# Differential attention and mLSTM, routed experts, then a second attention layer

A Trainium2 kernel in Tile, and a series of changes to it. Each change is traced through the code, then its result is given.

The first phase projects the normalised input, runs differential attention and mLSTM heads as interleaved Python generators, and adds the output projection into `x1`. The expert phase routes each token, then walks 16 expert pairs in 8 groups, with an `overflow` loop under `tc.If` after the first group. Expert weights arrive as 192 chunks on the sync queue, 12 per pair, in a ring of 11 SBUF slots with one buffer per tag; `load_chunks` writes a load once the slot's previous chunk has been used in the code, and `ple_rows` borrows three ring slots. Matmuls write four PSUM tags, `mm`, `sc`, `pt` and `po`, with 3, 2, 2 and 1 banks. Tile dependencies and slot releases order the engines, and a second attention and feed-forward layer then reuses the slots through `FR`.

## The inputs

The reference program's inputs, by name, type and shape:

~~~text
x: float32 [1, 512, 1024]
norm1_w: float32 [1, 1024]
w_in: float32 [1, 1024, 3592]
b_igate: float32 [1, 4]
b_fgate: float32 [1, 4]
conv_w: float32 [1, 4, 1024]
conv_b: float32 [1, 1024]
m_norm_w: float32 [1, 128]
q_norm_w: float32 [1, 64]
k_norm_w: float32 [1, 64]
lambda_q1: float32 [1, 64]
lambda_k1: float32 [1, 64]
lambda_q2: float32 [1, 64]
lambda_k2: float32 [1, 64]
a_norm_w: float32 [1, 128]
w_out: float32 [1, 1024, 1024]
norm2_w: float32 [1, 1024]
w_group: float32 [1, 1024, 4]
b_group: float32 [1, 4]
w_expert: float32 [1, 1024, 32]
b_expert: float32 [1, 32]
w_gate: float32 [1, 32, 1024, 512]
w_up: float32 [1, 32, 1024, 512]
w_down: float32 [1, 32, 512, 1024]
p_2: float32 [1, 1, 512, 256]
w_in_2: float32 [1, 1024, 1280]
w_pool_2: float32 [1, 4, 128, 128]
pool_scale_2: float32 [1, 512]
attn_sinks_2: float32 [1, 8]
w_out_2: float32 [1, 1024, 1024]
ln1_g_2: float32 [1, 1024]
ln1_b_2: float32 [1, 1024]
w_ff1_2: float32 [1, 1024, 4096]
w_ff2_2: float32 [1, 4096, 1024]
ln2_g_2: float32 [1, 1024]
ln2_b_2: float32 [1, 1024]
w_ple_2: float32 [1, 256, 1024]
w_ple_gate_2: float32 [1, 1024, 1024]
b_ple_gate_2: float32 [1, 1024]
~~~

## The kernel

This version passes the check below. Parts that the changes do not touch are left out, as marked.

~~~python
import math
from contextlib import ExitStack
import concourse.bass as bass
import concourse.tile as tile
from concourse import mybir
from concourse._compat import with_exitstack
F32 = mybir.dt.float32
F32R = mybir.dt.float32r
I32 = mybir.dt.int32
U32 = mybir.dt.uint32
AF = mybir.ActivationFunctionType
ALU = mybir.AluOpType
AX = mybir.AxisListType
PSUM = bass.MemoryType.PSUM
S, D = 512, 1024
NT = 4
EPS = 1e-6
BIG = 1e30
WB = 2112
LAMBDA_INIT = 0.8 - 0.6 * math.exp(0.0)
@with_exitstack
def hybrid_moe_block(ctx: ExitStack, tc: tile.TileContext, A, out):
    nc = tc.nc
    V, P, T, G = nc.vector, nc.scalar, nc.tensor, nc.gpsimd
    def bcast(ap, n, offset=0):
        return bass.AP(tensor=ap.tensor, offset=ap.offset + offset, ap=[[0, 128], [1, n]])
    const = ctx.enter_context(tc.tile_pool(name="const", bufs=1))
    small = ctx.enter_context(tc.tile_pool(name="small", bufs=4))
    big = ctx.enter_context(tc.tile_pool(name="big", bufs=3))
    psp = ctx.enter_context(tc.tile_pool(name="psp", bufs=2, space=PSUM))
    slots = ctx.enter_context(tc.tile_pool(name="slots", bufs=1, side="right"))
    NSLOT = 11
    RO = (10, 0, 1, 2, 4, 3, 5, 6, 7, 8, 9)
    def slot(i, dt=F32):
        return slots.tile([128, WB], dt, name=f"slot{i}", tag=f"s{i}")
    cur = {"raw": (0, 1), "hi": (2, 3), "lo": (4, 5), "n": 0}
    NPS = {"mm": 3, "sc": 2, "pt": 2, "po": 1}
    def bank(tag, shape=(128, 512)):
        return psp.tile(list(shape), F32, name=f"ps_{tag}", tag=tag, bufs=NPS[tag])
    def big_tile(shape, dt, name):
        return big.tile(shape, dt, name=name, tag="b16", bufs=3)
    def wload(parts, nk, n):
        raw = slot(cur["raw"][cur["n"] % 2])
        rv = raw[:, :nk * n].rearrange("p (k n) -> p k n", k=nk)
        o = 0
        for src, c, *ks in parts:
            if ks:
                nc.sync.dma_start(rv[:, ks[0]:ks[1]], src)
            else:
                nc.sync.dma_start(rv[:, :, o:o + c], src)
                o += c
        return rv
    def wsplit(rv, nk, n):
        hi = slot(cur["hi"][cur["n"] % 2], F32R)
        lo = slot(cur["lo"][cur["n"] % 2], F32R)
# ... lines 56 to 62 left out
        return hv, lv
    def wblock(parts, nk=8, n=256):
        return wsplit(wload(parts, nk, n), nk, n)
    def mm3(ps, lh, ll, rh, rl, first=True, last=True):
        seq = list(zip(lh, rh)) + list(zip(lh, rl)) + list(zip(ll, rh))
        for i, (a, b) in enumerate(seq):
            T.matmul(ps, a, b, start=first and i == 0, stop=last and i == len(seq) - 1)
    def rsqrt(dst, xh, n):
        t = small.tile([128, n], I32, name=f"rsi{n}")
        V.tensor_scalar(t, xh.bitcast(I32), 1, None, op0=ALU.logical_shift_right)
        y = small.tile([128, n], F32, name=f"rsy{n}")
        V.tensor_scalar(y.bitcast(I32), t, -1.0, 1593268703.0, op0=ALU.mult, op1=ALU.add)
        a = small.tile([128, n], F32, name=f"rsa{n}")
        for it in range(3):
            if n == 1:
                V.scalar_tensor_tensor(a, y, xh, y, op0=ALU.mult, op1=ALU.mult)
            else:
                V.tensor_tensor(a, y, y, op=ALU.mult)
                V.tensor_tensor(a, a, xh, op=ALU.mult)
            V.scalar_tensor_tensor(dst if it == 2 else y, a, 1.5, y, op0=ALU.subtract, op1=ALU.mult, reverse0=True)
    def run_all(*gens):
        gens = [iter(g) for g in gens]
        while gens:
            gens = [g for g in gens if next(g, StopIteration) is not StopIteration]
    x_in = A["x"].rearrange("o (t p) d -> p (o t) d", p=128)
    w_in = A["w_in"].rearrange("o (k p) n -> p (o k) n", p=128)
    es1 = ExitStack()
    pA = es1.enter_context(tc.tile_pool(name="pA", bufs=1))
    esx = ExitStack()
    px = esx.enter_context(tc.tile_pool(name="px", bufs=2))
    xts = []
    n1row = px.tile([128, D], F32, name="n1row", bufs=1)
    for t in range(NT):
        xt = px.tile([128, D], F32, name="xt", bufs=4)
        nc.sync.dma_start(xt, x_in[:, t])
        xts.append(xt)
        if t == 0:
            nc.scalar.dma_start(n1row, bcast(A["norm1_w"], D))
    def wi(c0, n):
        return [(w_in[:, :, c0:c0 + n], n)]
    C_MV, C_MO, C_G, C_AQ, C_AK, C_AV = 1024, 1536, 2048, 2056, 2568, 3080
    jp = const.tile([128, 128], I32)
    G.iota(jp, pattern=[[1, 128]], base=0, channel_multiplier=-1)
    ident = const.tile([128, 128], F32)
    V.tensor_scalar(ident, jp, 0.0, None, op0=ALU.is_equal)
    hTh = big_tile([128, 8, S], F32R, "hTh")
    hTl = big_tile([128, 8, S], F32R, "hTl")
    avt = big_tile([128, 2, NT, 512], F32, "avt")
    av, tsg = avt[:, 0], avt[:, 1]
    def half_ms(ss, n, eps):
        ms = small.tile([128, 1], F32, name="ms")
        V.tensor_scalar(ms, ss, 0.5 / n, 0.5 * eps, op0=ALU.mult, op1=ALU.add)
        return ms
    def turn(src, t, dh, dl, nch=8, c0=0):
        for j in range(0, nch, 4):
            pt = bank("pt", (128, 4, 128))
# ... lines 119 to 123 left out
    for t in range(NT):
        xn = px.tile([128, D], F32, name="xn")
        ss = small.tile([128, 1], F32, name="ss")
        P.activation(xn, xts[t], AF.Square, accum_out=ss)
        rs = small.tile([128, 1], F32, name="rs")
# ... lines 129 to 134 left out
    wk = es1.enter_context(tc.tile_pool(name="wk", bufs=2, reuse_waits="tile"))
    tri_incl = pA.tile([128, 128], F32)
    V.tensor_scalar(tri_incl, jp, 0.0, None, op0=ALU.is_ge)
    tri_strict = const.tile([128, 128], F32)
    V.tensor_scalar(tri_strict, jp, 0.0, None, op0=ALU.is_gt)
    ones = const.tile([128, 128], F32)
    V.memset(ones, 1.0)
    maskadd = pA.tile([128, 128], F32)
    V.tensor_scalar(maskadd, jp, 0.0, -BIG, op0=ALU.is_lt, op1=ALU.mult)
    NR = 56
    vrow = pA.tile([NR, 128], F32)
    VC = {}
# ... lines 147 to 157 left out
    cols = const.tile([128, NR], F32)
    def col(nm, i=0):
        c = VC[nm] + i
        return cols[:, c:c + 1]
    lam4 = pA.tile([128, 4, 64], F32)
    for i, nm in enumerate(("lambda_q1", "lambda_k1", "lambda_q2", "lambda_k2")):
        G.dma_start(lam4[:, i], bcast(A[nm], 64))
    gb = pA.tile([128, 8], F32)
    G.dma_start(gb[:, 0:4], bcast(A["b_igate"], 4))
    G.dma_start(gb[:, 4:8], bcast(A["b_fgate"], 4))
    mnw = pA.tile([128, 128], F32)
    G.dma_start(mnw, bcast(A["m_norm_w"], 128))
    anw = pA.tile([128, 128], F32)
    G.dma_start(anw, bcast(A["a_norm_w"], 128))
    pc0 = bank("pt")
    T.transpose(pc0[:, :r], vrow[:r], ident[:r, :r])
    V.tensor_copy(cols[:, :r], pc0[:, :r])
    neglam = const.tile([128, 1], F32)
    le = small.tile([128, 2], F32, name="le")
    lj = small.tile([128, 64], F32, name="lj")
    for i in range(2):
        V.scalar_tensor_tensor(lj, lam4[:, 2 * i], 1.0, lam4[:, 2 * i + 1], op0=ALU.mult, op1=ALU.mult,
                               accum_out=le[:, i:i + 1])
    lx = small.tile([128, 2], F32, name="lx")
    P.activation(lx, le, AF.Exp)
    V.scalar_tensor_tensor(neglam, lx[:, 1:2], LAMBDA_INIT, lx[:, 0:1], op0=ALU.subtract, op1=ALU.subtract)
    wqk = const.tile([128, 1], F32)
    V.scalar_tensor_tensor(wqk, col("q_norm_w"), 0.125, col("k_norm_w"), op0=ALU.mult, op1=ALU.mult)
    V.tensor_scalar(anw, anw, 1.0 - LAMBDA_INIT, None, op0=ALU.mult)
    def tok_proj(w, t, ncol, c0=0):
        hi, lo = w
        ps = bank("mm")
        ts = slice(t * 128, (t + 1) * 128)
        mm3(ps[:, :ncol], [hTh[:, k, ts] for k in range(8)], [hTl[:, k, ts] for k in range(8)],
            [hi[:, k, c0:c0 + ncol] for k in range(8)], [lo[:, k, c0:c0 + ncol] for k in range(8)])
        return ps
    def feat_proj(w, c0):
        hi, lo = w
        ps = bank("mm")
        mm3(ps, [hi[:, k, c0:c0 + 128] for k in range(8)], [lo[:, k, c0:c0 + 128] for k in range(8)],
            [hTh[:, k] for k in range(8)], [hTl[:, k] for k in range(8)])
        return ps
    mv1 = slot(10)[:, :NT * 4 * 129].rearrange("p (t h d) -> p t h d", t=NT, h=4)
    gpre = pA.tile([128, NT, 8], F32)
    V.memset(mv1[:, :, :, 128:129], 1.0)
# ... lines 203 to 205 left out
    def qk_slab(hd, i):
        if hd not in qks:
            qks[hd] = slot(6 + hd)
        return qks[hd][:, i * S:(i + 1) * S]
    def hm_slab(chunk, i):
        pr = (chunk // 2 + 2) % 4
        if pr not in hms:
            hms[pr] = slot(6 + pr, F32R)
        j = 2 * (chunk % 2) + i
        return hms[pr][:, j * S:(j + 1) * S]
    def qk_units(c0, b, is_k, blk=None):
        blk = blk or wblock(wi(c0 + 256 * b, 256))
        qn = []
        for t in range(NT):
            ps = tok_proj(blk, t, 256)
            sq = wk.tile([128, 256], F32, name="sq")
            P.activation(sq, ps[:, :256], AF.Square)
            q = wk.tile([128, 4, 64], F32, name="qn", bufs=5)
            P.activation(q, ps[:, :256].rearrange("p (g d) -> p g d", g=4), AF.Copy)
            ss = small.tile([128, 4], F32, name="qss")
            V.tensor_reduce(ss, sq.rearrange("p (g d) -> p g d", g=4), axis=AX.X, op=ALU.add)
            ms = small.tile([128, 4], F32, name="qms")
            V.tensor_scalar(ms, ss, 0.5 / 64, 0.5 * EPS, op0=ALU.mult, op1=ALU.add)
            rs = small.tile([128, 4], F32, name="qrs")
            rsqrt(rs, ms, 4)
            G.tensor_tensor(q, q, rs[:, :, None].to_broadcast([128, 4, 64]), op=ALU.mult)
            qn.append(q)
            yield
        for h in range(2):
            hd = 2 * b + h
            pt = bank("pt", (128, 4, 128))
            for t in range(NT):
                T.transpose(pt[:, t], qn[t][:, 2 * h:2 * h + 2].rearrange("p g d -> p (g d)"), ident)
            ptf = pt.rearrange("p a b -> p (a b)")
            if is_k:
                for c in range(2):
                    o = qk_slab(hd, 1 + c)
                    cs, zs = slice(c * 64, c * 64 + 64), slice((1 - c) * 64, (1 - c) * 64 + 64)
                    G.memset(o[zs], 0.0)
                    P.activation(o[cs], ptf[cs], AF.Copy, scale=wqk[cs])
                    akT[hd, c] = o
            else:
                aqT[hd] = qk_slab(hd, 0)
                P.activation(aqT[hd], ptf, AF.Copy)
        yield
    def copy_units(c0, b, dst):
        blk = wblock(wi(c0 + 256 * b, 256))
        for t in range(NT):
            ps = tok_proj(blk, t, 256)
            dst(t, b, ps[:, :256])
            yield
    def av_dst(t, b, ps):
        P.activation(av[:, t, 256 * b:256 * b + 256], ps, AF.Copy)
    def mv_dst(t, b, ps):
        P.activation(mv1[:, t, 2 * b:2 * b + 2, :128], ps.rearrange("p (h d) -> p h d", h=2), AF.Copy)
    def mo_units(b):
        n = 256 if b == 0 else 264
        blk = wblock(wi(C_MO + 256 * b, n), n=n)
        for t in range(NT):
            ps = tok_proj(blk, t, n)
            th = wk.tile([128, 256], F32, name="sq")
# ... lines 267 to 271 left out
    def diff_units(h):
        po = bank("po", (128, NT, 128))
        r0s = small.tile([128, NT], F32, name="r0s")
        for t in range(NT):
            L = (t + 1) * 128
            ts = slice(t * 128, t * 128 + 128)
            nm = small.tile([128, 2], F32, name="nm")
            sm = small.tile([128, 2], F32, name="sm")
            p = []
            for c in range(2):
                sc = bank("sc")
                V.memset(sc[0:64, L - 64:L], -BIG)
                T.matmul(sc[:, :L - 64], aqT[h][:, ts], akT[h, c][:, :L - 64], start=True, stop=True)
                T.matmul(sc[64:128, L - 64:L], aqT[h][:, t * 128 + 64:t * 128 + 128], akT[h, c][:, L - 64:L],
                         start=True, stop=True, skip_group_check=True)
                V.tensor_reduce(nm[:, c:c + 1], sc[:, :L], axis=AX.X, op=ALU.max, negate=True)
                pc = wk.tile([128, S], F32, name=f"p{c}")
                P.activation(pc[:, :L], sc[:, :L], AF.Exp, bias=nm[:, c:c + 1], accum_out=sm[:, c:c + 1])
                p.append(pc)
            yield
            rr = small.tile([128, 2], F32, name="rr")
            V.reciprocal(rr, sm)
            V.tensor_copy(r0s[:, t:t + 1], rr[:, 0:1])
            cc = small.tile([128, 1], F32, name="cc")
            V.tensor_scalar(cc, sm[:, 0:1], rr[:, 1:2], neglam, op0=ALU.mult, op1=ALU.mult)
            V.scalar_tensor_tensor(p[0][:, :L], p[1][:, :L], cc, p[0][:, :L], op0=ALU.mult, op1=ALU.add)
            pt = bank("pt", (128, 4, 128))
            for j in range(t + 1):
                T.transpose(pt[:, j], p[0][:, j * 128:(j + 1) * 128], ident)
            aT = wk.tile([128, 4, 128], F32, name="aT")
            P.activation(aT[:, :t + 1], pt[:, :t + 1], AF.Copy)
            for j in range(t + 1):
                T.matmul(po[:, t], aT[:, j], av[:, j, h * 128:(h + 1) * 128], start=j == 0, stop=j == t)
        o = wk.tile([128, NT, 128], F32, name="oh")
        V.tensor_tensor(o, po, r0s[:, :, None].to_broadcast([128, NT, 128]), op=ALU.mult)
        yield
        norm_turn(o, anw, EPS, 4 + h)
        yield
    def norm_turn(o, wrow, eps, chunk):
        sq = wk.tile([128, NT, 128], F32, name="nsq", bufs=1)
        P.activation(sq, o, AF.Square)
        ss = small.tile([128, NT], F32, name="qss")
        V.tensor_reduce(ss, sq, axis=AX.X, op=ALU.add)
        ms = small.tile([128, NT], F32, name="qms")
        V.tensor_scalar(ms, ss, 0.5 / 128, 0.5 * eps, op0=ALU.mult, op1=ALU.add)
        rs = small.tile([128, NT], F32, name="qrs")
        rsqrt(rs, ms, NT)
        pt = bank("pt", (128, 4, 128))
        for t in range(NT):
            V.scalar_tensor_tensor(o[:, t], o[:, t], rs[:, t:t + 1], wrow, op0=ALU.mult, op1=ALU.mult)
            T.transpose(pt[:, t], o[:, t], ident)
        ptf = pt.rearrange("p a b -> p (a b)")
        hmTh[chunk] = hm_slab(chunk, 0)
        hmTl[chunk] = hm_slab(chunk, 1)
        P.activation(hmTh[chunk], ptf, AF.Copy)
        V.tensor_tensor(hmTl[chunk], ptf, hmTh[chunk].bitcast(F32), op=ALU.subtract)
    gcol = pA.tile([128, NT, 4], F32)
    em = pA.tile([128, NT, 4], F32)
    mrow_d = tc.dram_tile([4, S], F32, name="mrow_d")
    def gates():
        gi = gpre[:, :, 0:4]
        gf = gpre[:, :, 4:8]
        gt = pA.tile([128, 6, NT, 4], F32, name="gt")
# ... lines 335 to 348 left out
        grow = wk.tile([4, S], F32, name="p0")
        V.tensor_copy(grow, pg)
        Mrow = wk.tile([4, S], F32, name="p1")
# ... lines 352 to 359 left out
    def mlstm_proj_units(h):
        blk = wblock([(w_in[:, :, h * 128:(h + 1) * 128], 128), (w_in[:, :, 512 + h * 128:512 + (h + 1) * 128], 128)])
        for i in range(2):
            ps = feat_proj(blk, 128 * i)
            ch = 4 * i + h
            y = wk.tile([128, S], F32, name=f"mqk{i}", bufs=2)
            P.activation(y, ps, AF.Identity, bias=col("conv_b", ch), scale=col("conv_w", 3 * 8 + ch))
            for j in (2, 1, 0):
                d = 3 - j
                V.scalar_tensor_tensor(y[:, d:], ps[:, :S - d], col("conv_w", j * 8 + ch), y[:, d:],
                                       op0=ALU.mult, op1=ALU.add)
            th = wk.tile([128, S], F32, name="cth", bufs=1)
            P.activation(th, y, AF.Tanh, scale=0.5)
            V.scalar_tensor_tensor(y, th, 1.0, y, op0=ALU.add, op1=ALU.mult)
            mqk[h, i] = y
            yield
    def mlstm_units(h):
        q, k = mqk[h, 0], mqk[h, 1]
        MB = wk.tile([128, S], F32, name="MB", bufs=2)
        nc.sync.dma_start(MB, bass.AP(tensor=mrow_d.tensor, offset=mrow_d.offset + h * S, ap=[[0, 128], [1, S]]))
        V.tensor_scalar(MB, MB, -1.0, None, op0=ALU.mult)
        dm = wk.tile([128, 4, 128], F32, name="dm", bufs=1)
        V.tensor_tensor(dm, MB.rearrange("p (a b) -> p a b", a=4),
                        maskadd[:, None, :].to_broadcast([128, 4, 128]), op=ALU.add)
        PT = []
        for j in range(NT):
            n = S - 128 * j
            d = wk.tile([128, n], F32, name=f"D{j}", bufs=1)
            P.activation(d[:, :128], dm[:, j], AF.Exp, bias=gcol[:, j, h:h + 1])
            if n > 128:
                P.activation(d[:, 128:], MB[:, 128 * (j + 1):], AF.Exp, bias=gcol[:, j, h:h + 1])
            ps = bank("sc")
            T.matmul(ps[:, :n], k[:, 128 * j:128 * (j + 1)], q[:, 128 * j:], start=True, stop=True)
            V.scalar_tensor_tensor(d, ps[:, :n], 0.25 * 128.0 ** -0.5, d, op0=ALU.mult, op1=ALU.mult)
            PT.append(d)
            yield
        o = wk.tile([128, NT, 128], F32, name="oh")
        for t in range(NT):
            pn = bank("pt", (128, 129))
            for j in range(t + 1):
                T.matmul(pn, PT[j][:, (t - j) * 128:(t - j + 1) * 128], mv1[:, j, h], start=j == 0, stop=j == t)
            da = small.tile([128, 1], F32, name="da")
            V.tensor_scalar(da, pn[:, 128:129], -1.0, em[:, t, h:h + 1], op0=ALU.mult, op1=ALU.max)
            V.tensor_scalar(da, pn[:, 128:129], da, None, op0=ALU.max)
            rd = small.tile([128, 1], F32, name="rd")
            V.reciprocal(rd, da)
            V.scalar_tensor_tensor(o[:, t], pn[:, :128], rd, tsg[:, t, h * 128:(h + 1) * 128],
                                   op0=ALU.mult, op1=ALU.mult)
            if t % 2:
                yield
        norm_turn(o, mnw, 4 * EPS, h)
        yield
    run_all(qk_units(C_AQ, 0, False, blk0))
    run_all(qk_units(C_AK, 0, True))
    run_all(copy_units(C_AV, 0, av_dst))
    run_all(diff_units(0), qk_units(C_AQ, 1, False))
    run_all(diff_units(1), qk_units(C_AK, 1, True))
    run_all(copy_units(C_AV, 1, av_dst))
    run_all(diff_units(2), mo_units(1))
    gates()
    run_all(diff_units(3), mo_units(0))
    run_all(copy_units(C_MV, 0, mv_dst))
    run_all(copy_units(C_MV, 1, mv_dst))
    run_all(mlstm_proj_units(0))
    run_all(mlstm_units(0), mlstm_proj_units(1))
    run_all(mlstm_units(1), mlstm_proj_units(2))
    w_out = A["w_out"].rearrange("o (k p) n -> p (o k) n", p=128)
    x1 = big_tile([128, NT, D], F32, "x1")
    def wo_tile(w, ws, ks, t, c0, n):
        ps = bank("mm")
        ts = slice(t * 128, (t + 1) * 128)
        mm3(ps[:, :n], [hmTh[k][:, ts] for k in ks], [hmTl[k][:, ts] for k in ks],
            [w[0][:, i, ws:ws + n] for i in range(len(ks))], [w[1][:, i, ws:ws + n] for i in range(len(ks))])
        xs = x1[:, t, c0:c0 + n]
        V.tensor_tensor(xs, ps[:, :n], xs, op=ALU.add)
    def woA_units():
        for b in range(4):
            w = wblock([(w_out[:, 4:8, 256 * b:256 * b + 256], 256, 0, 4), (w_out[:, 0:2, 256 * b:256 * b + 256], 256, 4, 6)],
                       nk=6, n=256)
            for t in range(NT):
                wo_tile(w, 0, (4, 5, 6, 7, 0, 1), t, 256 * b, 256)
                yield
    run_all(mlstm_units(2), mlstm_proj_units(3))
    nc.sync.dma_start(x1, x_in)
    run_all(mlstm_units(3), woA_units())
    woB = wblock([(w_out[:, 2:4], D)], nk=2, n=D)
    es1.close()
    wg_d = A["w_gate"].rearrange("o e (k p) n -> (o e) p k n", p=128)
    wu_d = A["w_up"].rearrange("o e (k p) n -> (o e) p k n", p=128)
    wd_d = A["w_down"].rearrange("o e (k p) n -> (o e) p k n", p=128)
    chunk_src = []
    for pr in range(16):
        for src in (wg_d, wu_d):
            for kh in range(2):
                for e in (2 * pr, 2 * pr + 1):
                    chunk_src.append(src[e, :, 4 * kh:4 * kh + 4, :])
        for nh in range(2):
            for e in (2 * pr, 2 * pr + 1):
                chunk_src.append(wd_d[e, :, :, 512 * nh:512 * nh + 512])
    chunks = []
    ring = []
    G_PLE = 4
    cap = [24 * G_PLE + NSLOT - 3]
    def next_slot(what, dt=F32):
        ring.append(what)
        return slot(RO[(len(ring) - 1) % NSLOT], dt)
    def load_chunks(at):
        while len(chunks) < min(cap[0], len(chunk_src)) and (len(ring) < NSLOT or ring[-NSLOT] < at):
            c = next_slot(len(chunks))[:, :2048].rearrange("p (k n) -> p k n", k=4)
            nc.sync.dma_start(c, chunk_src[len(chunks)])
            chunks.append(c)
    es_rt = ExitStack()
    prt = es_rt.enter_context(tc.tile_pool(name="prt", bufs=1, reuse_waits="tile"))
    es2 = ExitStack()
    pR = es2.enter_context(tc.tile_pool(name="pR", bufs=2, reuse_waits="tile"))
    wr = prt.tile([128, 8, 36], F32, name="wr")
    G.dma_start(wr[:, :, 0:4], A["w_group"].rearrange("o (k p) n -> p (o k) n", p=128))
    G.dma_start(wr[:, :, 4:36], A["w_expert"].rearrange("o (k p) n -> p (o k) n", p=128))
    rb = prt.tile([128, 36], F32, name="rb")
    G.dma_start(rb[:, 0:4], bcast(A["b_group"], 4))
    G.dma_start(rb[:, 4:36], bcast(A["b_expert"], 32))
    pin = prt.tile([128, NT, 256], F32, name="pin")
    G.dma_start(pin, A["p_2"].rearrange("a b (t p) c -> p (a b t) c", p=128))
    praw = prt.tile([128, 2, D], F32, name="praw")
    G.dma_start(praw, A["w_ple_2"].rearrange("o (k p) n -> p (o k) n", p=128))
    for k in range(8):
        V.tensor_scalar(wr[:, k], wr[:, k], col("norm2_w", k), None, op0=ALU.mult)
    ioti = pR.tile([128, 256], I32, name="ioti", bufs=1)
    G.iota(ioti, pattern=[[1, 256]], base=0, channel_multiplier=0)
    io256 = prt.tile([128, 256], F32, name="io256")
    G.tensor_copy(io256, ioti)
    iogi = pR.tile([128, 4, 8], I32, name="iogi", bufs=1)
    G.iota(iogi, pattern=[[1, 4], [0, 8]], base=0, channel_multiplier=0)
    iog = prt.tile([128, 32], F32, name="iog")
    G.tensor_copy(iog, iogi.rearrange("p a b -> p (a b)"))
    lg = prt.tile([128, NT, 40], F32, name="lg")
    G.memset(lg, -3.0e38)
    g8 = prt.tile([128, NT, 8], F32, name="g8")
    e8 = prt.tile([128, NT, 8], F32, name="e8")
    ef = prt.tile([128, NT, 2], F32, name="ef")
    oh = prt.tile([128, NT, 2, 32], F32, name="oh_e")
    tot = prt.tile([128, NT, 32], F32, name="tot")
    rk = prt.tile([128, NT, 2], F32, name="rk")
    slotn = prt.tile([128, NT, 2], F32, name="slotn")
    wt = prt.tile([128, NT, 2], F32, name="wt")
    h2h = big_tile([128, NT, D], F32R, "h2h")
    h2l = big_tile([128, NT, D], F32R, "h2l")
    def one_hot(oh_, sl, t, n):
        o = prt.tile([128, 256], F32, name="o1", bufs=2)
        V.tensor_scalar(o[:, :n], io256[:, :n], sl[:, t, 0:1], None, op0=ALU.is_equal)
        V.scalar_tensor_tensor(oh_[:, t, :n], io256[:, :n], sl[:, t, 1:2], o[:, :n], op0=ALU.is_equal, op1=ALU.add)
    def group_hot():
        return prt.tile([128, NT, 256], F32R, name="ohp", bufs=1)
    def route_tile(t):
        xr = x1[:, t]
        s2 = small.tile([128, 2], F32, name="s2")
        for j in range(2):
            sq = pR.tile([128, 512], F32, name="sq2")
            P.activation(sq, xr[:, 512 * j:512 * j + 512], AF.Square, accum_out=s2[:, j:j + 1])
        hT = pR.tile([128, 8, 128], F32, name="h2T")
# ... lines 520 to 524 left out
        ss = small.tile([128, 1], F32, name="ss")
        V.tensor_tensor(ss, s2[:, 0:1], s2[:, 1:2], op=ALU.add)
        rs = small.tile([128, 1], F32, name="rs")
# ... lines 528 to 534 left out
        gix = small.tile([128, 8], U32, name="gix")
        V.max_index(gix, g8[:, t], lg[:, t, 0:8])
        gf_ = small.tile([128, 1], F32, name="gixf")
        V.tensor_copy(gf_, gix[:, 0:1])
        el = small.tile([128, 32], F32, name="el")
# ... lines 540 to 542 left out
        eix = small.tile([128, 8], U32, name="eix")
# ... lines 544 to 551 left out
        oj = small.tile([128, 2, 32], F32, name="oj")
        V.tensor_tensor(oj, oh[:, t], pc[:, None, :].to_broadcast([128, 2, 32]), op=ALU.mult)
        V.tensor_reduce(rk[:, t], oj, axis=AX.X, op=ALU.add)
        far = small.tile([128, 2], F32, name="far")
        V.tensor_scalar(far, rk[:, t], 64.0, -65536.0, op0=ALU.is_ge, op1=ALU.mult)
        near = small.tile([128, 2], F32, name="near")
        V.scalar_tensor_tensor(near, ef[:, t], 64.0, rk[:, t], op0=ALU.mult, op1=ALU.add)
        V.tensor_tensor(slotn[:, t], near, far, op=ALU.add)
        one_hot(hot0, slotn, t, 256)
        P.activation(h2h[:, t], xr, AF.Copy, scale=rs)
        if t < NT - 1:
            h2 = pR.tile([128, D], F32, name="h2", bufs=1)
            P.activation(h2, xr, AF.Copy, scale=rs)
            G.tensor_tensor(h2l[:, t], h2, h2h.bitcast(F32)[:, t], op=ALU.subtract)
        else:
            for j in (0, 512):
                V.scalar_tensor_tensor(h2l[:, t, j:j + 512], xr[:, j:j + 512], rs, h2h.bitcast(F32)[:, t, j:j + 512],
                                       op0=ALU.mult, op1=ALU.subtract)
    hot0 = group_hot()
    load_chunks(0)
    for t in range(NT):
        wo_tile(woB, 0, (2, 3), t, 0, 512)
        wo_tile(woB, 512, (2, 3), t, 512, 512)
        route_tile(t)
    es2.close()
    es3 = ExitStack()
    mp = es3.enter_context(tc.tile_pool(name="mp", bufs=2, reuse_waits="tile"))
    def evict_x(xT, j, ps, nb, n):
        if (j // nb) % 2:
            w = cols[:, VC["norm2_w"] + j:VC["norm2_w"] + j + nb, None]
            V.tensor_tensor(xT[:, j:j + nb, :n], ps, w.to_broadcast([128, nb, n]), op=ALU.mult)
        else:
            for c in range(nb):
                P.activation(xT[:, j + c, :n], ps[:, c], AF.Copy, scale=col("norm2_w", j + c))
    def dispatch(oh_, n, by_tile=False):
        xT = mp.tile([128, 8, 256], F32, name="xT", bufs=1)
        nb = 512 // n
        def part(ps, j, c, t):
            ds_ = slice((j + c) * 128, (j + c) * 128 + 128)
            for i, hh in enumerate((h2h, h2l)):
                T.matmul(ps[:, c], hh[:, t, ds_], oh_[:, t, :n],
                         start=i == 0 and t == 0 and (c == 0 or not by_tile), stop=i == 1 and t == NT - 1,
                         skip_group_check=by_tile)
        if by_tile:
            pss = [bank(b, (128, nb, n)) for b in ("mm", "mm", "mm", "po")]
            for t in range(NT):
                for j in range(4):
                    for c in range(nb):
                        part(pss[j], nb * j, c, t)
            for j in range(4):
                evict_x(xT, nb * j, pss[j], nb, n)
            return xT
        for j in range(0, 8, nb):
            ps = bank("pt", (128, nb, n))
            for c in range(nb):
                for t in range(NT):
                    part(ps, j, c, t)
            evict_x(xT, j, ps, nb, n)
        return xT
    def turn_hot(oh_, c0, n):
        pt = bank("pt", (128, NT, 128))
        for t in range(NT):
            T.transpose(pt[:n, t], oh_.bitcast(F32)[:, t, c0:c0 + n], ident)
        oT = mp.tile([128, NT, 128], F32R, name="oT", bufs=2)
        P.activation(oT[:n], pt[:n], AF.Copy)
        return oT
    def expert_rows(xT, c0, n, hot, wsrc):
        ne = n // 64
        gu = []
        for m in range(2):
            ps = bank("mm")
            for kh in range(2):
                for k in range(4):
                    for e in range(ne):
                        T.matmul(ps[64 * e:64 * e + 64], xT[:, 4 * kh + k, c0 + 64 * e:c0 + 64 * e + 64],
                                 wsrc(m, kh, e, k),
                                 start=kh == 0 and k == 0, stop=kh == 1 and k == 3, skip_group_check=True)
            gu.append(ps)
        oT, ws = hot()
        sl = mp.tile([128, 512], F32, name="sl", bufs=1)
        P.activation(sl[:n], gu[0][:n], AF.Silu)
        V.tensor_tensor(sl[:n], sl[:n], gu[1][:n], op=ALU.mult)
        pt = bank("pt", (128, 4, 128))
        for c in range(4):
            T.transpose(pt[:, c, :n], sl[:n, c * 128:(c + 1) * 128], ident[:n, :n])
        hT = mp.tile([128, 4, 128], F32, name="hT", bufs=1)
        P.activation(hT[:, :, :n], pt[:, :, :n], AF.Copy)
        for nh in range(2):
            ps = bank("mm")
            for k in range(4):
                for e in range(ne):
                    T.matmul(ps[64 * e:64 * e + 64], hT[:, k, 64 * e:64 * e + 64], wsrc(2, nh, e, k),
                             start=k == 0, stop=k == 3, skip_group_check=True)
            yh = mp.tile([128, 512], F32R, name="yh", bufs=2)
            yl = mp.tile([128, 512], F32R, name="yl", bufs=2)
            P.activation(yh[:n], ps[:n], AF.Copy, scale=ws[:n])
            V.scalar_tensor_tensor(yl[:n], ps[:n], ws[:n], yh.bitcast(F32)[:n], op0=ALU.mult, op1=ALU.subtract)
            for t in range(NT):
                pc = bank("sc")
                T.matmul(pc, oT[:n, t], yh[:n], start=True, stop=False)
                T.matmul(pc, oT[:n, t], yl[:n], start=False, stop=True)
                xs = x1[:, t, 512 * nh:512 * nh + 512]
                V.tensor_tensor(xs, pc, xs, op=ALU.add)
    xT = dispatch(hot0, 256, by_tile=True)
    gw = prt.tile([128, NT, 8], F32, name="gw")
    for t in range(NT):
        V.tensor_scalar(gw[:, t, 0:1], g8[:, t, 0:1], -1.0, None, op0=ALU.mult)
        P.activation(gw[:, t, 4:8], lg[:, t, 0:4], AF.Exp, bias=gw[:, t, 0:1], accum_out=gw[:, t, 1:2])
    V.tensor_tensor(gw[:, :, 2:3], e8[:, :, 1:2], e8[:, :, 0:1], op=ALU.subtract)
    P.activation(gw[:, :, 2:3], gw[:, :, 2:3], AF.Exp)
    V.scalar_tensor_tensor(gw[:, :, 3:4], gw[:, :, 2:3], 1.0, gw[:, :, 1:2], op0=ALU.add, op1=ALU.mult)
    V.reciprocal(wt[:, :, 0:1], gw[:, :, 3:4])
    V.tensor_tensor(wt[:, :, 1:2], wt[:, :, 0:1], gw[:, :, 2:3], op=ALU.mult)
    wd = prt.tile([128, NT, 2, 32], F32, name="wd")
    V.tensor_tensor(wd, oh, wt[:, :, :, None].to_broadcast([128, NT, 2, 32]), op=ALU.mult)
    V.tensor_tensor(wd[:, :, 0], wd[:, :, 0], wd[:, :, 1], op=ALU.add)
    wds = prt.tile([128, NT, 32, 2], F32R, name="wds")
    V.tensor_copy(wds[:, :, :, 0], wd[:, :, 0])
    V.tensor_tensor(wds[:, :, :, 1], wd[:, :, 0], wds.bitcast(F32)[:, :, :, 0], op=ALU.subtract)
    def slot_weights(oh_, c0, pr):
        pw = bank("po", (128, 4))
        for t in range(NT):
            T.matmul(pw, oh_[:, t, c0:c0 + 128], wds[:, t, 2 * pr:2 * pr + 2].rearrange("p e i -> p (e i)"),
                     start=t == 0, stop=t == NT - 1)
        ws = mp.tile([128, 1], F32, name="ws", bufs=3)
        for e in range(2):
            V.tensor_reduce(ws[64 * e:64 * e + 64], pw[64 * e:64 * e + 64, 2 * e:2 * e + 2], axis=AX.X, op=ALU.add)
        return ws
    def overflow():
# ... lines 681 to 683 left out
        novi = prt.tile([128, 32], I32, name="novi")
        V.tensor_scalar(novi, pcn, 1.0, -1.0, op0=ALU.max, op1=ALU.add)
        V.tensor_scalar(novi, novi, 6, None, op0=ALU.logical_shift_right)
        nov = prt.tile([128, 32], F32, name="nov")
        V.tensor_copy(nov, novi)
        oincl = prt.tile([128, 32], F32, name="oincl")
        V.tensor_tensor_scan(oincl, nov, nov, 0.0, op0=ALU.add, op1=ALU.bypass)
        obase = prt.tile([128, 32], F32, name="obase")
        V.tensor_tensor(obase, oincl, nov, op=ALU.subtract)
        novt = prt.tile([1, 1], I32, name="novt")
        V.tensor_copy(novt, oincl[0:1, 31:32])
        n_over = nc.values_load(novt[0:1, 0:1], min_val=0, max_val=15)
        with tc.If(n_over > 0):
            rki = prt.tile([128, NT, 2], I32, name="rki")
            V.tensor_copy(rki, rk)
            rqi = prt.tile([128, 2, NT, 2], I32, name="rqi")
            V.tensor_scalar(rqi[:, 0], rki, 6, None, op0=ALU.logical_shift_right)
            V.tensor_scalar(rqi[:, 1], rki, 63, None, op0=ALU.bitwise_and)
            rq = prt.tile([128, 2, NT, 2], F32, name="rq")
            V.tensor_copy(rq, rqi)
            osl = prt.tile([128, NT, 2], F32, name="osl")
            for t in range(NT):
                oj = small.tile([128, 2, 32], F32, name="oj")
                V.tensor_tensor(oj, oh[:, t], obase[:, None, :].to_broadcast([128, 2, 32]), op=ALU.mult)
                b0 = small.tile([128, 2], F32, name="ob0")
                V.tensor_reduce(b0, oj, axis=AX.X, op=ALU.add)
                q0 = small.tile([128, 2], F32, name="q0")
# ... lines 711 to 715 left out
            ce = prt.tile([1, 16, 32], F32, name="oce")
            V.tensor_tensor(ce, io256[0:1, :16, None].to_broadcast([1, 16, 32]),
                            oincl[0:1, None, :].to_broadcast([1, 16, 32]), op=ALU.is_ge)
            oe = prt.tile([1, 16], F32, name="oe")
            V.tensor_reduce(oe, ce, axis=AX.X, op=ALU.add)
            oei = prt.tile([1, 16], I32, name="oei")
# ... lines 722 to 725 left out
            with tc.For_i(0, n_over, 1) as i:
                ei = prt.tile([1, 1], I32, name="lei")
# ... lines 728 to 731 left out
                for t in range(NT):
                    one_hot(oh_, osl, t, 64)
                    for c in range(2):
                        o = prt.tile([128, 256], F32, name="o1", bufs=2)
                        V.tensor_scalar(o[:, :64], io256[:, :64], osl[:, t, c:c + 1], None, op0=ALU.is_equal)
                        T.matmul(pw[:64, 0:1], o[:, :64], wt[:, t, c:c + 1], start=t == 0 and c == 0,
                                 stop=t == NT - 1 and c == 1)
                ws = mp.tile([128, 1], F32, name="ws", bufs=3)
                V.tensor_copy(ws[:64], pw[:64, 0:1])
                xT = dispatch(oh_, 64)
                oT = turn_hot(oh_, 0, 64)
                def wsrc(m, half, e, k):
                    w = mp.tile([128, 512], F32, name="lw", bufs=2)
                    src = (wg_d, wu_d, wd_d)[m][bass.ds(ev, 1)].rearrange("e p k n -> p (e k) n")
                    nc.sync.dma_start(w, src[:, 4 * half + k] if m < 2 else src[:, k, 512 * half:512 * half + 512])
                    return w
                expert_rows(xT, 0, 64, lambda: (oT, ws), wsrc)
                V.tensor_scalar(osl, osl, -64.0, None, op0=ALU.add)
    ple = tc.dram_tile([S, D], F32, name="ple")
    def ple_rows():
        cap[0] = len(chunk_src)
        wv = [next_slot(-1, F32R)[:, :2 * D].rearrange("p (k n) -> p k n", k=2) for _ in range(2)]
        P.activation(wv[0], praw, AF.Copy)
        V.tensor_tensor(wv[1], praw, wv[0].bitcast(F32), op=ALU.subtract)
        pT = next_slot(-1, F32R)[:, :4 * S].rearrange("p (i k s) -> p i k s", i=2, k=2)
        for k in range(2):
            pt = bank("pt", (128, 4, 128))
            for t in range(NT):
                T.transpose(pt[:, t], pin[:, t, k * 128:(k + 1) * 128], ident)
            ptf = pt.rearrange("p a b -> p (a b)")
            P.activation(pT[:, 0, k], ptf, AF.Copy)
            V.tensor_tensor(pT[:, 1, k], ptf, pT.bitcast(F32)[:, 0, k], op=ALU.subtract)
        for t in range(NT):
            ts = slice(t * 128, (t + 1) * 128)
            for h in range(2):
                ps = bank("mm")
                hs = slice(512 * h, 512 * h + 512)
                mm3(ps, [pT[:, 0, k, ts] for k in range(2)], [pT[:, 1, k, ts] for k in range(2)],
                    [wv[0][:, k, hs] for k in range(2)], [wv[1][:, k, hs] for k in range(2)])
                pst = mp.tile([128, 512], F32, name="pst", bufs=1)
                P.activation(pst, ps, AF.Copy, scale=0.5)
                nc.scalar.dma_start(ple[ts, hs], pst)
    for g in range(8):
        if g == G_PLE:
            ple_rows()
        if g:
            oh_ = group_hot()
            sl = small.tile([128, NT, 2], F32, name="slp")
# ... lines 780 to 784 left out
            oh_ = hot0
        for i in range(2):
            pr = 2 * g + i
            def wsrc(m, half, e, k):
                c = 12 * pr + 4 * m + 2 * half
                if e == 0 and k == 0:
                    load_chunks(c)
                return chunks[c + e][:, k]
            def hot():
                return turn_hot(oh_, 128 * i, 128), slot_weights(oh_, 128 * i, pr)
            expert_rows(xT, 128 * i, 128, hot, wsrc)
        if g == 0:
            overflow()
    es3.close()
    es_rt.close()
    FR = [RO[(len(ring) + i) % NSLOT] for i in range(NSLOT)]
    cur.update(raw=(FR[0], FR[1]), hi=(FR[2], FR[3]), lo=(FR[4], FR[5]), n=0)
    w_in2 = A["w_in_2"].rearrange("o (k p) n -> p (o k) n", p=128)
    def wi2(*spans):
        return wblock([(w_in2[:, :, a:b], b - a) for a, b in spans])
    kv = wi2((1024, 1280))
    h_h = big_tile([128, 8, S], F32R, "h_h")
    h_l = big_tile([128, 8, S], F32R, "h_l")
    def tok3(w, t, ncol, c0=0):
        hi, lo = w
        ps = bank("mm")
        ts = slice(t * 128, (t + 1) * 128)
        mm3(ps[:, :ncol], [h_h[:, k, ts] for k in range(8)], [h_l[:, k, ts] for k in range(8)],
            [hi[:, k, c0:c0 + ncol] for k in range(8)], [lo[:, k, c0:c0 + ncol] for k in range(8)])
        return ps
    def feat3(w, c0, ps=None, a=0, b=S):
        hi, lo = w
        ps = ps or bank("mm")
        mm3(ps[:, a:b], [hi[:, k, c0:c0 + 128] for k in range(8)], [lo[:, k, c0:c0 + 128] for k in range(8)],
            [h_h[:, k, a:b] for k in range(8)], [h_l[:, k, a:b] for k in range(8)])
        return ps
    def quad(i):
        return slot(i, F32R)[:, :4 * S].rearrange("p (c s) -> p c s", c=4)
    yTh = quad(FR[7]), quad(FR[8])
    yTl = quad(FR[9]), quad(FR[10])
    es6 = ExitStack()
    pa = es6.enter_context(tc.tile_pool(name="pa", bufs=2, reuse_waits="tile"))
    scr = pa.tile([128, NT, 2, 256], F32, name="sc")
# ... lines 828 to 833 left out
    V.tensor_tensor(ob, ob, ob2, op=ALU.add)
    bias = slot(FR[6])[:, :2048].rearrange("p (c g j) -> p c g j", c=4, g=2)
    for c in range(4):
        for g in range(2):
            V.scalar_tensor_tensor(bias[:, c, g], nd, 2.0 ** -(4 * g + c + 1), ob, op0=ALU.mult, op1=ALU.add)
    sink = pa.tile([128, 2, 4], F32, name="sink", bufs=1)
    nc.scalar.dma_start(sink.rearrange("p a b -> p (a b)"), bcast(A["attn_sinks_2"], 8))
    wp = pa.tile([128, 4, 128], F32, name="wp", bufs=1)
    nc.scalar.dma_start(wp, A["w_pool_2"].rearrange("o g c d -> c (o g) d"))
    cnt = pa.tile([128, 16], I32, name="cnt", bufs=1)
    G.iota(cnt, pattern=[[1, 16]], base=1, channel_multiplier=0)
    cfix = pa.tile([128, 5, 16], F32, name="cfix", bufs=1)
# ... lines 846 to 849 left out
    kT = [pa.tile([128, S], F32, name=f"kT{g}", bufs=1) for g in range(2)]
    vv = pa.tile([128, NT, 128], F32, name="vv", bufs=1)
    ya = pa.tile([128, NT, 512], F32, name="ya", bufs=1)
    pads = [pa.tile([128, 16 + S], F32, name=f"pad{i}", bufs=1) for i in range(3)]
# ... lines 854 to 857 left out
    def swa_units(c, qT):
        sc = pa.tile([128, NT, 2, 256], F32, name="sc")
        mx = small.tile([128, NT, 2], F32, name="wmx")
# ... lines 861 to 873 left out
        nm = small.tile([128, NT, 2], F32, name="wnm")
        V.tensor_scalar(nm, mx, -1.0, None, op0=ALU.mult)
        es_ = small.tile([128, NT, 2], F32, name="wes")
        V.tensor_tensor(es_, nm, sk, op=ALU.add)
        P.activation(es_, es_, AF.Exp)
        sm = small.tile([128, NT, 2], F32, name="wsm")
        po = bank("po", (128, NT, 2, 64))
        for n in range(NT):
# ... lines 882 to 884 left out
            eT = pa.tile([128, 2, 2, 128], F32, name="eT")
# ... lines 886 to 901 left out
        rr = small.tile([128, NT, 2], F32, name="wrr")
# ... lines 903 to 907 left out
    def pool_group(g, ps):
# ... lines 909 to 917 left out
        dT = pa.tile([128, S], F32, name="dT", bufs=1)
# ... lines 919 to 925 left out
    def q_units(b):
        q0 = 512 + 128 * b
        w = wi2(*[(q0 + 256 * g + 64 * c, q0 + 256 * g + 64 * c + 64) for c in range(2) for g in range(2)])
        for c in range(2):
            ps = feat3(w, 128 * c)
            qT = pa.tile([128, S], F32, name="qT")
            P.activation(qT, ps, AF.Copy)
            qTs[2 * b + c] = qT
            yield
    def u_units(b):
        w = wi2((256 * b, 256 * b + 256))
        for c in range(2):
            ps = feat3(w, 128 * c)
            pool_group(2 * b + c, ps)
            yield
# ... lines 941 to 949 left out
    ALPHA = 2.0 ** 0.25
    def wo2_block(r0, nh):
        return wblock([(w_out2[:, r0:r0 + 4, 512 * nh:512 * nh + 512], 512)], nk=4, n=512)
# ... lines 953 to 962 left out
    def wo2A_units():
        for nh in range(2):
            w = wo2_block(0, nh)
            for t in range(NT):
                wo2_tile(w, (0, 1, 2, 3), t, nh)
                yield
# ... lines 969 to 976 left out
    pv = es7.enter_context(tc.tile_pool(name="pv", bufs=2, reuse_waits="tile"))
    def row(nm):
        t = pv.tile([128, D], F32, name="row")
        nc.scalar.dma_start(t, bcast(A[nm], D))
        return t
    bst = [const.tile([128, 2, 6], F32, name=f"bst{t}") for t in range(NT)]
    def ln_stats(t, h):
        V.bn_stats(bst[t][:, h], x1[:, t, 512 * h:512 * h + 512])
    def layer_norm(t, gr, br):
        mv = small.tile([128, 2], F32, name="bmv")
        V.bn_aggr(mv, bst[t])
        ve = small.tile([128, 1], F32, name="ms")
        V.tensor_scalar(ve, mv[:, 1:2], 0.5, 0.5e-5, op0=ALU.mult, op1=ALU.add)
        rs = small.tile([128, 1], F32, name="rs")
# ... lines 991 to 1005 left out
    pf = es7.enter_context(tc.tile_pool(name="pf", bufs=2, reuse_waits="tile"))
    pv = pf
    for hf in range(2):
        qs = [pf.tile([128, 4, S], F32R, name=f"fq{i}", bufs=1) for i in range(3)] + [quad(FR[6 + i]) for i in range(5)]
        fh = [qs[2 * (i // 4)][:, i % 4] for i in range(16)]
        fl = [qs[2 * (i // 4) + 1][:, i % 4] for i in range(16)]
        def ff1_out(i, ps):
            r = pf.tile([128, S], F32, name="fr")
            P.activation(r, ps, AF.Relu)
            V.tensor_tensor(r, ps, r, op=ALU.mult)
            P.activation(fh[i], r, AF.Copy)
            V.tensor_tensor(fl[i], r, fh[i].bitcast(F32), op=ALU.subtract)
# ... lines 1018 to 1066 left out
    pv = es8.enter_context(tc.tile_pool(name="pz", bufs=2, reuse_waits="tile"))
    bg = row("b_ple_gate_2")
    pl = [pv.tile([128, D], F32, name=f"pl{t}", bufs=1) for t in range(NT)]
# ... lines 1070 to 1073 left out
    for b in range(4):
        cs = slice(256 * b, 256 * b + 256)
        w = wblock([(w_pg[:, :, cs], 256)])
        for t in range(NT):
            ps = tok3(w, t, 256)
            z = pv.tile([128, 256], F32, name="z", bufs=4)
# ... lines 1080 to 1085 left out
_INS = ["x", "norm1_w", "w_in", "b_igate", "b_fgate", "conv_w", "conv_b", "m_norm_w", "q_norm_w", "k_norm_w",
# ... lines 1087 to 1090 left out
def kernel(**inputs):
# ... lines 1092 to 1096 left out
    for name in _INS:
        a = _np.ascontiguousarray(inputs[name])
        arrays[f"in_{name}_dram"] = a
        aps[name] = nc.dram_tensor(f"in_{name}_dram", a.shape, mybir.dt.from_np(a.dtype), kind="ExternalInput").ap()
    out = nc.dram_tensor("out_0_dram", (1, S, D), F32, kind="ExternalOutput").ap()
# ... lines 1102 to 1106 left out
~~~

## The check

Each version is built for the chip and then run in the instruction-level simulator with its race detector on. The run must end, and the outputs must be finite and agree with the reference within bounds. A version can fail by a data race (a PSUM bank conflict among them), a semaphore race, a deadlock, NaN or inf, wrong values, a read of memory that it has not written, or a refusal by the build. The simulator fills memory that was never written with NaN and refuses most reads of bytes that still belong to an earlier tile. Tile gives a tile its slot at its first write; tiles of one tag take their slots in the order in which the code first writes them, while other ready work may be reordered; a deadlock over slots is found when the kernel is built.

## Change 1, to the kernel above

~~~diff
--- before.py
+++ after.py
@@ -458,8 +458,8 @@
                 chunk_src.append(wd_d[e, :, :, 512 * nh:512 * nh + 512])
     chunks = []
     ring = []
-    G_PLE = 4
-    cap = [24 * G_PLE + NSLOT - 3]
+    P_PLE = 11
+    cap = [12 * P_PLE + NSLOT - 3]
     def next_slot(what, dt=F32):
         ring.append(what)
         return slot(RO[(len(ring) - 1) % NSLOT], dt)
@@ -615,6 +615,7 @@
         oT = mp.tile([128, NT, 128], F32R, name="oT", bufs=2)
         P.activation(oT[:n], pt[:n], AF.Copy)
         return oT
+    fill = [iter(())]
     def expert_rows(xT, c0, n, hot, wsrc):
         ne = n // 64
         gu = []
@@ -627,6 +628,7 @@
                                  wsrc(m, kh, e, k),
                                  start=kh == 0 and k == 0, stop=kh == 1 and k == 3, skip_group_check=True)
             gu.append(ps)
+            next(fill[0], None)
         oT, ws = hot()
         sl = mp.tile([128, 512], F32, name="sl", bufs=1)
         P.activation(sl[:n], gu[0][:n], AF.Silu)
@@ -652,6 +654,7 @@
                 T.matmul(pc, oT[:n, t], yl[:n], start=False, stop=True)
                 xs = x1[:, t, 512 * nh:512 * nh + 512]
                 V.tensor_tensor(xs, pc, xs, op=ALU.add)
+            next(fill[0], None)
     xT = dispatch(hot0, 256, by_tile=True)
     gw = prt.tile([128, NT, 8], F32, name="gw")
     for t in range(NT):
@@ -761,6 +764,7 @@
             ptf = pt.rearrange("p a b -> p (a b)")
             P.activation(pT[:, 0, k], ptf, AF.Copy)
             V.tensor_tensor(pT[:, 1, k], ptf, pT.bitcast(F32)[:, 0, k], op=ALU.subtract)
+        yield
         for t in range(NT):
             ts = slice(t * 128, (t + 1) * 128)
             for h in range(2):
@@ -771,9 +775,8 @@
                 pst = mp.tile([128, 512], F32, name="pst", bufs=1)
                 P.activation(pst, ps, AF.Copy, scale=0.5)
                 nc.scalar.dma_start(ple[ts, hs], pst)
+                yield
     for g in range(8):
-        if g == G_PLE:
-            ple_rows()
         if g:
             oh_ = group_hot()
             sl = small.tile([128, NT, 2], F32, name="slp")
@@ -785,6 +788,8 @@
             oh_ = hot0
         for i in range(2):
             pr = 2 * g + i
+            if pr == P_PLE:
+                fill[0] = ple_rows()
             def wsrc(m, half, e, k):
                 c = 12 * pr + 4 * m + 2 * half
                 if e == 0 and k == 0:
~~~

The change turns `ple_rows` into a generator that `expert_rows` advances through `fill`, starting inside pair 11. Two things are to be checked: whether the slots that `next_slot` takes at the first advance hold only chunks already consumed, and whether `wv` and `pT` keep their slots until the last `ple_rows` matmul without a chunk load that earlier expert matmuls need waiting on them.

`cap` is 12·11 + 11 − 3 = 140, so chunks 0 to 139 are loaded when pair 11 begins, and pairs 0 to 10 have used 0 to 131. The first advance follows the `m = 0` matmuls of pair 11. There `next_slot` takes the slots of chunks 129, 130 and 131, which are slots 7, 8 and 9. All three are consumed, so the first place holds.

Each `expert_rows` advances the generator four times. When pair 11 reaches `nh = 0`, only the setup and one of the eight steps are written. `load_chunks(140)` appends chunks 146 and 147, then meets `ring[-NSLOT]` equal to −1 three times. Since −1 < 140, chunks 148, 149 and 150 are written into slots 7, 8 and 9.

With one buffer per tag, the load of 148 waits for `wv[0]`, which is read until the last step, in pair 13. Steps written after pair 12's `m = 1` need an `mm` bank, first written after that loop's own bank. That bank's first matmul reads chunk 12·12 + 4 = 148. The load waits for the steps, the steps for the bank, and the bank for the load.

Verdict: it deadlocks.

Result: the version deadlocked.

~~~text
DeadlockException: Deadlock detected!
Tile ohp_7082 (needed by I-7087, InstTensorScalarPtr from kernel.py::510) is waiting for a slot of tag 'ohp' (without tag= or offset=, a tile's tag is its name) of pool 'prt' (bufs=1); all of that tag's slots are held by ohp_6660.
Tile o1_7091 (needed by I-7092, InstTensorScalarPtr from kernel.py::509) is waiting for a slot of tag 'o1' (without tag= or offset=, a tile's tag is its name) of pool 'prt' (bufs=2); all of that tag's slots are held by o1_7085, o1_7088.
Tile slot7_6573 (needed by I-6574, InstDMACopy from kernel.py::469) is waiting for a slot of tag 's7' of pool 'slots' (bufs=1); all of that tag's slots are held by slot7_6485.
[cut]
~~~

## Change 2, to the kernel above

~~~diff
--- before.py
+++ after.py
@@ -457,15 +457,18 @@
             for e in (2 * pr, 2 * pr + 1):
                 chunk_src.append(wd_d[e, :, :, 512 * nh:512 * nh + 512])
     chunks = []
-    ring = []
-    G_PLE = 4
-    cap = [24 * G_PLE + NSLOT - 3]
-    def next_slot(what, dt=F32):
-        ring.append(what)
-        return slot(RO[(len(ring) - 1) % NSLOT], dt)
+    P_PLE = 11
+    cap = [12 * P_PLE + NSLOT - 3]
+    free = list(RO)
+    held = []
+    ring_used = [0]
     def load_chunks(at):
-        while len(chunks) < min(cap[0], len(chunk_src)) and (len(ring) < NSLOT or ring[-NSLOT] < at):
-            c = next_slot(len(chunks))[:, :2048].rearrange("p (k n) -> p k n", k=4)
+        while ring_used[0] < at:
+            free.append(held.pop(0))
+            ring_used[0] += 1
+        while free and len(chunks) < min(cap[0], len(chunk_src)):
+            held.append(free.pop(0))
+            c = slot(held[-1])[:, :2048].rearrange("p (k n) -> p k n", k=4)
             nc.sync.dma_start(c, chunk_src[len(chunks)])
             chunks.append(c)
     es_rt = ExitStack()
@@ -615,6 +618,7 @@
         oT = mp.tile([128, NT, 128], F32R, name="oT", bufs=2)
         P.activation(oT[:n], pt[:n], AF.Copy)
         return oT
+    fill = [iter(())]
     def expert_rows(xT, c0, n, hot, wsrc):
         ne = n // 64
         gu = []
@@ -627,6 +631,7 @@
                                  wsrc(m, kh, e, k),
                                  start=kh == 0 and k == 0, stop=kh == 1 and k == 3, skip_group_check=True)
             gu.append(ps)
+            next(fill[0], None)
         oT, ws = hot()
         sl = mp.tile([128, 512], F32, name="sl", bufs=1)
         P.activation(sl[:n], gu[0][:n], AF.Silu)
@@ -652,6 +657,7 @@
                 T.matmul(pc, oT[:n, t], yl[:n], start=False, stop=True)
                 xs = x1[:, t, 512 * nh:512 * nh + 512]
                 V.tensor_tensor(xs, pc, xs, op=ALU.add)
+            next(fill[0], None)
     xT = dispatch(hot0, 256, by_tile=True)
     gw = prt.tile([128, NT, 8], F32, name="gw")
     for t in range(NT):
@@ -750,10 +756,11 @@
     ple = tc.dram_tile([S, D], F32, name="ple")
     def ple_rows():
         cap[0] = len(chunk_src)
-        wv = [next_slot(-1, F32R)[:, :2 * D].rearrange("p (k n) -> p k n", k=2) for _ in range(2)]
+        lent = [free.pop(0) for _ in range(3)]
+        wv = [slot(i, F32R)[:, :2 * D].rearrange("p (k n) -> p k n", k=2) for i in lent[:2]]
         P.activation(wv[0], praw, AF.Copy)
         V.tensor_tensor(wv[1], praw, wv[0].bitcast(F32), op=ALU.subtract)
-        pT = next_slot(-1, F32R)[:, :4 * S].rearrange("p (i k s) -> p i k s", i=2, k=2)
+        pT = slot(lent[2], F32R)[:, :4 * S].rearrange("p (i k s) -> p i k s", i=2, k=2)
         for k in range(2):
             pt = bank("pt", (128, 4, 128))
             for t in range(NT):
@@ -761,6 +768,7 @@
             ptf = pt.rearrange("p a b -> p (a b)")
             P.activation(pT[:, 0, k], ptf, AF.Copy)
             V.tensor_tensor(pT[:, 1, k], ptf, pT.bitcast(F32)[:, 0, k], op=ALU.subtract)
+        yield
         for t in range(NT):
             ts = slice(t * 128, (t + 1) * 128)
             for h in range(2):
@@ -771,9 +779,10 @@
                 pst = mp.tile([128, 512], F32, name="pst", bufs=1)
                 P.activation(pst, ps, AF.Copy, scale=0.5)
                 nc.scalar.dma_start(ple[ts, hs], pst)
+                if t == NT - 1 and h == 1:
+                    free.extend(lent)
+                yield
     for g in range(8):
-        if g == G_PLE:
-            ple_rows()
         if g:
             oh_ = group_hot()
             sl = small.tile([128, NT, 2], F32, name="slp")
@@ -785,6 +794,10 @@
             oh_ = hot0
         for i in range(2):
             pr = 2 * g + i
+            if pr == P_PLE:
+                load_chunks(12 * pr)
+                fill[0] = ple_rows()
+                next(fill[0])
             def wsrc(m, half, e, k):
                 c = 12 * pr + 4 * m + 2 * half
                 if e == 0 and k == 0:
@@ -797,7 +810,7 @@
             overflow()
     es3.close()
     es_rt.close()
-    FR = [RO[(len(ring) + i) % NSLOT] for i in range(NSLOT)]
+    FR = free + held
     cur.update(raw=(FR[0], FR[1]), hi=(FR[2], FR[3]), lo=(FR[4], FR[5]), n=0)
     w_in2 = A["w_in_2"].rearrange("o (k p) n -> p (o k) n", p=128)
     def wi2(*spans):
~~~

The change replaces the ring with `free` and `held` slot lists and makes `ple_rows` a generator, started at pair 11, that borrows three slots and returns them. Two things are to be checked: whether `lent` stays out of `free` until the last matmul reading `wv` and `pT` is issued, and whether `free + held` names every slot exactly once when `FR` is built.

At pair 11, chunks stand at the cap of 12·11 + 8 = 140. `load_chunks(12 * pr)` raises `ring_used` to 132, leaving 8 slots in `held` and 3 in `free`. `lent` pops all three, so no load can pick them. The other eight rotate: `load_chunks(c)` frees only chunks below `c`, whose matmuls are already written, and loads through `c + 7`, so `c` and `c + 1` are always present.

The explicit `next(fill[0])` runs the setup, and four advances per `expert_rows` place the eight steps in pairs 11 and 12. `free.extend(lent)` stands in step `t == NT - 1 and h == 1`, after its `mm3`. The first load into a lent slot is therefore in pair 13, behind every read of `wv` and `pT`. A step's `mm` bank is released by its own copy to `pst`, which needs no later expert matmul.

A slot only moves between `free`, `held` and `lent`, and `lent` is returned once. After `load_chunks(190)`, all 192 chunks are loaded, with 2 slots held and 9 free. `free + held` names each of the 11 slots once.

Verdict: it passes the check.

Result: the version passed the check.

## Change 3, to the kernel above

~~~diff
--- before.py
+++ after.py
@@ -458,8 +458,8 @@
                 chunk_src.append(wd_d[e, :, :, 512 * nh:512 * nh + 512])
     chunks = []
     ring = []
-    G_PLE = 4
-    cap = [24 * G_PLE + NSLOT - 3]
+    P_PLE = 11
+    cap = [12 * P_PLE + NSLOT - 3]
     def next_slot(what, dt=F32):
         ring.append(what)
         return slot(RO[(len(ring) - 1) % NSLOT], dt)
@@ -615,6 +615,7 @@
         oT = mp.tile([128, NT, 128], F32R, name="oT", bufs=2)
         P.activation(oT[:n], pt[:n], AF.Copy)
         return oT
+    fill = [iter(())]
     def expert_rows(xT, c0, n, hot, wsrc):
         ne = n // 64
         gu = []
@@ -627,6 +628,7 @@
                                  wsrc(m, kh, e, k),
                                  start=kh == 0 and k == 0, stop=kh == 1 and k == 3, skip_group_check=True)
             gu.append(ps)
+            next(fill[0], None)
         oT, ws = hot()
         sl = mp.tile([128, 512], F32, name="sl", bufs=1)
         P.activation(sl[:n], gu[0][:n], AF.Silu)
@@ -652,6 +654,7 @@
                 T.matmul(pc, oT[:n, t], yl[:n], start=False, stop=True)
                 xs = x1[:, t, 512 * nh:512 * nh + 512]
                 V.tensor_tensor(xs, pc, xs, op=ALU.add)
+            next(fill[0], None)
     xT = dispatch(hot0, 256, by_tile=True)
     gw = prt.tile([128, NT, 8], F32, name="gw")
     for t in range(NT):
@@ -761,6 +764,7 @@
             ptf = pt.rearrange("p a b -> p (a b)")
             P.activation(pT[:, 0, k], ptf, AF.Copy)
             V.tensor_tensor(pT[:, 1, k], ptf, pT.bitcast(F32)[:, 0, k], op=ALU.subtract)
+        yield
         for t in range(NT):
             ts = slice(t * 128, (t + 1) * 128)
             for h in range(2):
@@ -771,9 +775,8 @@
                 pst = mp.tile([128, 512], F32, name="pst", bufs=1)
                 P.activation(pst, ps, AF.Copy, scale=0.5)
                 nc.scalar.dma_start(ple[ts, hs], pst)
+                yield
     for g in range(8):
-        if g == G_PLE:
-            ple_rows()
         if g:
             oh_ = group_hot()
             sl = small.tile([128, NT, 2], F32, name="slp")
@@ -785,6 +788,10 @@
             oh_ = hot0
         for i in range(2):
             pr = 2 * g + i
+            if pr == P_PLE:
+                load_chunks(12 * pr)
+                fill[0] = ple_rows()
+                next(fill[0])
             def wsrc(m, half, e, k):
                 c = 12 * pr + 4 * m + 2 * half
                 if e == 0 and k == 0:
~~~

The change makes `ple_rows` a generator whose setup runs before pair 11, after `load_chunks(12 * pr)`, and whose remaining steps `expert_rows` advances. Two things are to be checked: whether the slots taken by `next_slot` at setup hold only consumed chunks, and whether `load_chunks` leaves the `-1` ring entries of `wv` and `pT` alone until their last matmul is issued.

`cap` is 140, and pair 10's last call, `load_chunks(130)`, has already reached it, so `load_chunks(12 * pr)` adds nothing. The last 11 ring entries are chunks 129 to 139. Setup takes the slots of 129, 130 and 131, which are slots 7, 8 and 9. Pairs 0 to 10 have used chunks 0 to 131, so the first place holds.

In pair 11 the calls with 134, 136 and 138 load chunks 140 to 145, and two of the eight steps are written after the `m` iterations. At `nh = 0`, `load_chunks(140)` loads 146 and 147 over 138 and 139. `ring[-NSLOT]` is then −1 three times, below 140, so loads of 148, 149 and 150 are written for slots 7, 8 and 9, with six steps still to come.

Each of those tags has one buffer, so load 148 waits for `wv[0]` until the last step, at the end of pair 12. The step after pair 12's `m = 1` needs an `mm` bank, and that tag is first written in code order, behind the `m = 1` bank. That bank's first matmul reads chunk 12·12 + 4 = 148. The load, the steps and the bank wait in a circle.

Verdict: it deadlocks.

Result: the version deadlocked.

~~~text
DeadlockException: Deadlock detected!
Tile ohp_7082 (needed by I-7087, InstTensorScalarPtr from kernel.py::510) is waiting for a slot of tag 'ohp' (without tag= or offset=, a tile's tag is its name) of pool 'prt' (bufs=1); all of that tag's slots are held by ohp_6670.
Tile o1_7091 (needed by I-7092, InstTensorScalarPtr from kernel.py::509) is waiting for a slot of tag 'o1' (without tag= or offset=, a tile's tag is its name) of pool 'prt' (bufs=2); all of that tag's slots are held by o1_7085, o1_7088.
Tile slot7_6583 (needed by I-6584, InstDMACopy from kernel.py::469) is waiting for a slot of tag 's7' of pool 'slots' (bufs=1); all of that tag's slots are held by slot7_6468.
[cut]
~~~

## Change 4, on top of change 2

~~~diff
--- before.py
+++ after.py
@@ -169,21 +169,6 @@
     G.dma_start(mnw, bcast(A["m_norm_w"], 128))
     anw = pA.tile([128, 128], F32)
     G.dma_start(anw, bcast(A["a_norm_w"], 128))
-    pc0 = bank("pt")
-    T.transpose(pc0[:, :r], vrow[:r], ident[:r, :r])
-    V.tensor_copy(cols[:, :r], pc0[:, :r])
-    neglam = const.tile([128, 1], F32)
-    le = small.tile([128, 2], F32, name="le")
-    lj = small.tile([128, 64], F32, name="lj")
-    for i in range(2):
-        V.scalar_tensor_tensor(lj, lam4[:, 2 * i], 1.0, lam4[:, 2 * i + 1], op0=ALU.mult, op1=ALU.mult,
-                               accum_out=le[:, i:i + 1])
-    lx = small.tile([128, 2], F32, name="lx")
-    P.activation(lx, le, AF.Exp)
-    V.scalar_tensor_tensor(neglam, lx[:, 1:2], LAMBDA_INIT, lx[:, 0:1], op0=ALU.subtract, op1=ALU.subtract)
-    wqk = const.tile([128, 1], F32)
-    V.scalar_tensor_tensor(wqk, col("q_norm_w"), 0.125, col("k_norm_w"), op0=ALU.mult, op1=ALU.mult)
-    V.tensor_scalar(anw, anw, 1.0 - LAMBDA_INIT, None, op0=ALU.mult)
     def tok_proj(w, t, ncol, c0=0):
         hi, lo = w
         ps = bank("mm")
@@ -409,9 +394,36 @@
                 yield
         norm_turn(o, mnw, 4 * EPS, h)
         yield
-    run_all(qk_units(C_AQ, 0, False, blk0))
-    run_all(qk_units(C_AK, 0, True))
-    run_all(copy_units(C_AV, 0, av_dst))
+    aq0 = qk_units(C_AQ, 0, False, blk0)
+    next(aq0)
+    pc0 = bank("pt")
+    T.transpose(pc0[:, :r], vrow[:r], ident[:r, :r])
+    V.tensor_copy(cols[:, :r], pc0[:, :r])
+    wqk = const.tile([128, 1], F32)
+    V.scalar_tensor_tensor(wqk, col("q_norm_w"), 0.125, col("k_norm_w"), op0=ALU.mult, op1=ALU.mult)
+    for _ in range(3):
+        next(aq0)
+    ak0 = qk_units(C_AK, 0, True)
+    next(ak0), next(ak0), next(ak0)
+    for _ in aq0:
+        pass
+    next(ak0)
+    av0 = copy_units(C_AV, 0, av_dst)
+    next(av0), next(av0), next(av0)
+    for _ in ak0:
+        pass
+    for _ in av0:
+        pass
+    neglam = const.tile([128, 1], F32)
+    le = small.tile([128, 2], F32, name="le")
+    lj = small.tile([128, 64], F32, name="lj")
+    for i in range(2):
+        V.scalar_tensor_tensor(lj, lam4[:, 2 * i], 1.0, lam4[:, 2 * i + 1], op0=ALU.mult, op1=ALU.mult,
+                               accum_out=le[:, i:i + 1])
+    lx = small.tile([128, 2], F32, name="lx")
+    P.activation(lx, le, AF.Exp)
+    V.scalar_tensor_tensor(neglam, lx[:, 1:2], LAMBDA_INIT, lx[:, 0:1], op0=ALU.subtract, op1=ALU.subtract)
+    V.tensor_scalar(anw, anw, 1.0 - LAMBDA_INIT, None, op0=ALU.mult)
     run_all(diff_units(0), qk_units(C_AQ, 1, False))
     run_all(diff_units(1), qk_units(C_AK, 1, True))
     run_all(copy_units(C_AV, 1, av_dst))
@@ -440,7 +452,7 @@
                 wo_tile(w, 0, (4, 5, 6, 7, 0, 1), t, 256 * b, 256)
                 yield
     run_all(mlstm_units(2), mlstm_proj_units(3))
-    nc.sync.dma_start(x1, x_in)
+    G.dma_start(x1, x_in)
     run_all(mlstm_units(3), woA_units())
     woB = wblock([(w_out[:, 2:4], D)], nk=2, n=D)
     es1.close()
@@ -457,7 +469,7 @@
             for e in (2 * pr, 2 * pr + 1):
                 chunk_src.append(wd_d[e, :, :, 512 * nh:512 * nh + 512])
     chunks = []
-    P_PLE = 11
+    P_PLE = 9
     cap = [12 * P_PLE + NSLOT - 3]
     free = list(RO)
     held = []
~~~

The change defers the `cols`, `wqk`, `neglam` and `anw` setup, interleaves `aq0`, `ak0` and `av0`, moves the `x1` load to the GPSIMD queue and sets `P_PLE` to 9. Two things are to be checked: whether the `qn` tiles live across `aq0` and `ak0` can all obtain slots with `bufs=5`, and whether every read of the deferred tiles follows its write.

`aq0` writes four `qn` tiles and `ak0` three more before `aq0` is drained: seven against `bufs=5`. The sixth and seventh wait for `aq0` tiles, whose last readers are the transposes in `aq0`'s tail. That tail uses `pt` banks, `ident` and `qk_slab` tiles, and no `mm`, `sq` or `small` tile that `ak0` holds. It can therefore run while two `ak0` copies wait, and it releases four slots. `ak0` then holds at most four.

`wqk` is read only under `if is_k`, first in `ak0`'s tail, which `for _ in ak0` runs after `cols` and `wqk` are written; the other printed reads of `cols` stand in `mlstm_proj_units` and in later phases. `neglam` and the scaled `anw` are read from `diff_units`, first called after both writes. The `x1` load keeps its place in the code, and `wo_tile` still depends on it from the GPSIMD queue.

With `P_PLE = 9` the cap is 116. `load_chunks(108)` leaves 8 slots held and 3 free, exactly what `lent` pops. Pairs 9 and 10 hold the eight steps, so the slots return after the last `mm3`.

Verdict: it passes the check.

Result: the version passed the check.
